# A change to a kernel

A Trainium2 kernel in Tile. Each change is traced through the code before it is run; then its result is given, and at the end why.

## The inputs

From the reference program:

~~~python
D_MODEL = 2048
BATCH = 1
SEQ = 1024
DEPTH = 1
PLE_DIM = 256
ATTN_WIDTH = D_MODEL // 2
POOL_WIDTH = D_MODEL - ATTN_WIDTH
HEAD_DIM = 64
N_HEADS = ATTN_WIDTH // HEAD_DIM
N_KV_HEADS = max(1, N_HEADS // 8)
KV_GROUP = N_HEADS // N_KV_HEADS
WINDOW = 128
BLOCK = WINDOW
POOL_WINDOWS = (2, 4, 8, 16)
N_POOL_GROUPS = len(POOL_WINDOWS)
POOL_GROUP_DIM = POOL_WIDTH // N_POOL_GROUPS
REL_BUCKETS = 32
REL_MAX_DIST = 128
LN_EPS = 1e-5
DEEPNORM_ALPHA = (2.0 * DEPTH) ** 0.25
DEEPNORM_BETA = (8.0 * DEPTH) ** -0.25
Q_COLS = N_HEADS * HEAD_DIM
KV_COLS = N_KV_HEADS * HEAD_DIM
SPLIT_SIZES = (Q_COLS, KV_COLS, KV_COLS, ATTN_WIDTH, POOL_WIDTH, POOL_WIDTH)
SPLIT_POINTS = tuple(int(c) for c in np.cumsum(SPLIT_SIZES)[:-1])
IN_COLS = int(sum(SPLIT_SIZES))
kernel_name = "hymba_swa_sink_pool_deepnorm"
_drawn_inputs = setup_inputs
def setup_inputs(seed: int = 0) -> dict:
    key = jax.random.key(seed)
    ks = jax.random.split(key, 14)
    f32 = jnp.float32
    x = jax.random.normal(ks[0], (BATCH, SEQ, D_MODEL), f32)
    p = jax.random.normal(ks[1], (DEPTH, BATCH, SEQ, PLE_DIM), f32)
    w_in = jax.random.normal(ks[2], (DEPTH, D_MODEL, IN_COLS), f32) * D_MODEL ** -0.5
    b_in = jax.random.normal(ks[3], (DEPTH, IN_COLS), f32) * 0.02
    w_out = jax.random.normal(ks[4], (DEPTH, D_MODEL, D_MODEL), f32) * (D_MODEL ** -0.5 * DEEPNORM_BETA)
    attn_sinks = jax.random.normal(ks[5], (DEPTH, N_HEADS), f32) * 0.5
    rel_bias = jax.random.normal(ks[6], (REL_BUCKETS, N_HEADS), f32) * 0.1
    w_pool = jax.random.normal(ks[7], (DEPTH, N_POOL_GROUPS, POOL_GROUP_DIM, POOL_GROUP_DIM), f32) * POOL_GROUP_DIM ** -0.5
    pool_scale = 1.0 + 0.1 * jax.random.normal(ks[8], (DEPTH, POOL_WIDTH), f32)
    w_ple = jax.random.normal(ks[9], (DEPTH, PLE_DIM, D_MODEL), f32) * PLE_DIM ** -0.5
    w_gate_ple = jax.random.normal(ks[10], (DEPTH, D_MODEL, D_MODEL), f32) * D_MODEL ** -0.5
    ln_gain = 1.0 + 0.02 * jax.random.normal(ks[11], (DEPTH, D_MODEL), f32)
    ln_bias = 0.02 * jax.random.normal(ks[12], (DEPTH, D_MODEL), f32)
    return {"x": x, "p": p, "w_in": w_in, "b_in": b_in, "w_out": w_out,
            "attn_sinks": attn_sinks, "rel_bias": rel_bias, "w_pool": w_pool,
            "pool_scale": pool_scale, "w_ple": w_ple, "w_gate_ple": w_gate_ple,
            "ln_gain": ln_gain, "ln_bias": ln_bias}
def setup_inputs(seed=0):
    import zlib
    import numpy as np
    out = dict(_drawn_inputs(seed))
    spreads = {}
    factors = {'b_in': 8.0,
     'attn_sinks': 61.315,
     'rel_bias': 26.333,
     'pool_scale': 3.58,
     'ln_gain': 8.44,
     'ln_bias': 8.442}
    for name, (base, spread) in spreads.items():
        noise = np.random.default_rng([zlib.crc32(name.encode()), seed]).standard_normal(out[name].shape)
        drawn = base * np.exp(spread * noise) if base else spread * noise
        out[name] = __import__('jax').numpy.asarray(drawn.astype(out[name].dtype))
    for name, factor in factors.items():
        out[name] = (out[name] * factor).astype(out[name].dtype)
    return out
~~~

## The kernel

This version passes the check below.

~~~python
from contextlib import ExitStack
import numpy as np
import concourse.bass as bass
import concourse.tile as tile
from concourse import mybir
from concourse.masks import make_identity
F32 = mybir.dt.float32
F32R = mybir.dt.float32r
AF = mybir.ActivationFunctionType
ALU = mybir.AluOpType
PSUM = bass.MemoryType.PSUM
P = 128
T = 512
D = 2048
NB = 16
ALPHA = 2.0 ** 0.25
EPS = 1e-5
NEG = -1e30
Q0, KB, VB, GA0, U0, GP0 = 0, 8, 9, 10, 18, 26
C_BIN, C_PS, C_G, C_B, C_SINK, C_HEAD, C_N = 0, 34, 42, 58, 74, 138, 202
class Layer:
    def __init__(self, ctx, tc, x, p, win, wgate, wout, wple, wpool, cst, rel, out):
        self.tc, self.nc = tc, tc.nc
        self.x, self.p, self.wple, self.wpool, self.rel, self.out = x, p, wple, wpool, rel, out
        pool = lambda n, b, **k: ctx.enter_context(tc.tile_pool(name=n, bufs=b, **k))
        self.fix = pool("fix", 1)
        self.wraw = pool("wraw", 4)
        self.wsp = pool("wsp", 3)
        self.slots = pool("slots", 42)
        self.sm = pool("sm", 4)
        self.ps = pool("ps", 1, space=PSUM)
        self.stream = []
        for h in range(2):
            src = []
            first = [KB, VB, Q0] if h == 0 else [KB, VB]
            src += [(win, b, k) for k in range(2) for b in first]
            for j in range(8):
                if j or len(first) == 2:
                    src += [(win, Q0 + j, k) for k in range(2)]
                src += [(wgate, 2 * j + i, k) for i in range(2) for k in range(2)]
            src += [(win, GA0 + j, k) for j in range(8) for k in range(2)]
            src += [(wout, j, 0) for j in range(NB)]
            src += [(win, U0 + j, k) for j in range(8) for k in range(2)]
            src += [(win, GP0 + j, k) for j in range(8) for k in range(2)]
            src += [(wout, j, 1) for j in range(NB)]
            self.stream += src
        self.keep = {len(self.stream) - NB + j: (self.fix, f"xh{j}", f"xl{j}") for j in range(8)}
        self.keep[2] = (self.fix, "ehi", "elo")
        self.stream += [(wout, j, 1) for j in range(8, NB)]
        self.raw, self.unit = {}, {}
        self.n_dma = self.n_split = self.n_used = 0
        self.clock = 0
        self.todo = {}
        self.n = 0
        nc = self.nc
        self.cst = self.fix.tile([P, C_N], F32, name="cst")
        self.cst_src = cst
        self.xt = {}
    def name(self, s):
        self.n += 1
        return f"{s}_{self.n}"
    def slot(self, dt=F32):
        return self.slots.tile([P, T + 16], dt, name=self.name("s"), tag="s")
    def small(self, w):
        return self.sm.tile([P, 16], F32, name=self.name("m"), tag="m")[:, :w]
    def bank(self, tag, bufs, shape=(P, T)):
        return self.ps.tile(list(shape), F32, name=self.name(tag), tag=tag, bufs=bufs)
    def c(self, i, n=1):
        return self.cst[:, i : i + n]
    def tt(self, out, a, b, op, eng=None):
        (eng or self.nc.vector).tensor_tensor(out=out, in0=a, in1=b, op=op)
    def ident_act(self, out, a, bias=0.0, scale=1.0):
        self.nc.scalar.activation(out, a, AF.Identity, bias=bias, scale=scale)
    def lo(self, out, a, hi, eng=None):
        self.tt(out, a, hi.bitcast(F32), ALU.subtract, eng)
    def after(self, n, fn):
        self.todo.setdefault(self.clock + n, []).append(fn)
    def tick(self):
        self.clock += 1
        for fn in self.todo.pop(self.clock, []):
            fn()
    def drain(self):
        while self.todo:
            self.tick()
    def load_to(self, n):
        while self.n_dma < min(n, len(self.stream)):
            w, b, k = self.stream[self.n_dma]
            r = self.wraw.tile([P, 1024], F32, name=self.name("raw"), tag="raw")
            self.nc.sync.dma_start(out=r, in_=w[b, k])
            self.raw[self.n_dma] = r
            self.n_dma += 1
    def split_to(self, n):
        while self.n_split < min(n, len(self.stream)):
            self.load_to(self.n_split + 1)
            r = self.raw.pop(self.n_split)
            self.unit[self.n_split] = self.split_unit(r, self.keep.get(self.n_split))
            self.n_split += 1
    def split_unit(self, r, place=None, parts=1):
        pool, *tags = place or (self.wsp, "whi", "wlo")
        hi, lo = (pool.tile([P, 1024], F32R, name=self.name(t), tag=t) for t in tags)
        n = 1024 // parts
        for i in range(parts):
            f = slice(i * n, i * n + n)
            self.nc.scalar.copy(out=hi[:, f], in_=r[:, f])
            self.lo(lo[:, f], r[:, f], hi[:, f])
        return hi, lo
    def next_unit(self):
        k = self.n_used
        self.n_used += 1
        self.split_to(k + 3)
        self.load_to(k + 5)
        return self.unit.pop(k)
    def mm3(self, ps, w, x, start, stop):
        (wh, wl), (xh, xl) = w, x
        mm = self.nc.tensor.matmul
        mm(ps, wh, xh, start=start, stop=False)
        mm(ps, wh, xl, start=False, stop=False)
        mm(ps, wl, xh, start=False, stop=stop)
    def project(self, xs, units=2, nblk=1):
        outs = [self.bank(*(("mm", 3) if i < 2 else ("pv", 1))) for i in range(nblk)]
        for u in range(units):
            ws = [self.next_unit() for _ in range(nblk)]
            for k in range(8):
                for o, (wh, wl) in zip(outs, ws):
                    s = slice(k * P, (k + 1) * P)
                    kt = u * 8 + k
                    self.mm3(o, (wh[:, s], wl[:, s]), xs[kt], kt == 0, kt == 8 * units - 1)
                if k * nblk // 4 != (k * nblk + nblk) // 4:
                    self.tick()
        return outs
    def load_x(self, h, u):
        r = self.wraw.tile([P, 2, T], F32, name=self.name("xraw"), tag="raw")
        self.nc.sync.dma_start(out=r, in_=self.x[h, u])
        return r
    def split_x(self, r, u):
        hi = self.fix.tile([P, 2, T], F32R, name=self.name("xh"), tag=f"xh{u}")
        lo = self.fix.tile([P, 2, T], F32R, name=self.name("xl"), tag=f"xl{u}")
        self.nc.scalar.copy(out=hi, in_=r)
        self.lo(lo, r, hi)
        for k in range(2):
            self.xt[2 * u + k] = (hi[:, k, :], lo[:, k, :])
    def split_slots(self, src, eng=None):
        hi, lo = self.slot(F32R), self.slot(F32R)
        self.nc.scalar.copy(out=hi[:, :T], in_=src)
        self.lo(lo[:, :T], src, hi[:, :T], eng)
        return hi[:, :T], lo[:, :T]
    def keys(self, h, kps, vps):
        nc = self.nc
        if h:
            for t in self.ks:
                nc.scalar.copy(out=t[:, 0:P], in_=t[:, T : T + P].bitcast(F32))
            nc.scalar.copy(out=self.vs[:, 0], in_=self.vs[:, 4].bitcast(F32))
        kf = self.slot()
        self.ident_act(kf[:, :T], kps, self.c(C_BIN + KB))
        for g in range(2):
            s = slice(64 * g, 64 * g + 64)
            kh, kl = self.ks[2 * g], self.ks[2 * g + 1]
            for d in range(2):
                o = slice(64 * d, 64 * d + 64)
                nc.scalar.copy(out=kh[o, P : P + T], in_=kf[s, :T])
            for d in range(2):
                o = slice(64 * d, 64 * d + 64)
                if o == s:
                    self.lo(kl[o, P : P + T], kf[s, :T], kh[s, P : P + T])
            o = slice(64 - 64 * g, 128 - 64 * g)
            self.lo(kl[o, P : P + T], kf[s, :T], kh[s, P : P + T])
        vf = self.slot()
        self.ident_act(vf[:, :T], vps, self.c(C_BIN + VB))
        def tv():
            ps = self.bank("tr", 2, (P, 4, 2, 64))
            for b in range(4):
                nc.tensor.transpose(ps[:, b].rearrange("p g d -> p (g d)"), vf[:, b * P : (b + 1) * P], self.ident)
            hi = self.vs[:, 1:5, :, 0:64]
            nc.scalar.copy(out=hi, in_=ps)
            self.lo(self.vs[:, 1:5, :, 64:128], ps, hi)
        self.after(1, tv)
    def heads(self, h, j, qps):
        nc, g = self.nc, j // 4
        rq = self.slot()
        self.ident_act(rq[:, :T], qps, self.b8[:, j : j + 1], 0.125)
        qs = [self.slot(F32R), self.slot(F32R)]
        a, b = slice(0, 64), slice(64, 128)
        nc.scalar.copy(out=qs[0][a, :T], in_=rq[a, :T])
        self.lo(qs[0][b, :T], rq[a, :T], qs[0][a, :T])
        nc.scalar.copy(out=qs[1][b, :T], in_=rq[b, :T])
        self.lo(qs[1][a, :T], rq[b, :T], qs[1][b, :T])
        bias = self.slot()
        bias = bias[:, :T].rearrange("p (e k) -> p e k", e=2)
        nc.sync.dma_start(out=bias, in_=self.rel[j])
        kh, kl = self.ks[2 * g], self.ks[2 * g + 1]
        st = self.sm.tile([P, 64], F32, name=self.name("st"), tag="st", bufs=3)
        mx, neg, sk, den, rec = (st[:, 8 * i : 8 * i + 8] for i in range(5))
        sc = [self.slot() for _ in range(4)]
        sc = [s[:, :T].rearrange("p (e k) -> p e k", e=2) for s in sc]
        pt = {}
        pre = self.slot()
        pv = {}
        def k0(bq):
            return P if h == 0 and bq == 0 else 0
        def score(bq):
            ps = self.bank("sc", 2, (P, 2, 256))
            z = k0(bq)
            for e in range(2):
                q = qs[e][:, bq * P : (bq + 1) * P]
                for i, kk in enumerate((kh, kl)):
                    nc.tensor.matmul(ps[:, e, z:], q, kk[:, bq * P + z : bq * P + 256], start=i == 0, stop=i == 1)
            for e in range(2):
                nc.vector.tensor_tensor_reduce(
                    out=sc[bq][:, e, z:], in0=ps[:, e, z:], in1=bias[:, e, z:], op0=ALU.add, op1=ALU.max, scale=1.0,
                    scalar=self.c(C_SINK + 8 * j + 2 * bq + e), accum_out=mx[:, 2 * bq + e : 2 * bq + e + 1])
        def shift():
            nc.vector.tensor_scalar(out=neg, in0=mx, scalar1=-1.0, scalar2=None, op0=ALU.mult)
            self.tt(sk, self.c(C_SINK + 8 * j, 8), neg, ALU.add)
            nc.scalar.activation(sk, sk, AF.Exp)
        def softmax(bq):
            z, h2 = k0(bq), slice(2 * bq, 2 * bq + 2)
            for e in range(2):
                i = 2 * bq + e
                nc.scalar.activation(sc[bq][:, e, z:], sc[bq][:, e, z:], AF.Exp, bias=neg[:, i : i + 1],
                                     accum_out=den[:, i : i + 1])
            self.tt(den[:, h2], den[:, h2], sk[:, h2], ALU.add)
            nc.vector.reciprocal(out=rec[:, h2], in_=den[:, h2])
            old, cur = sc[bq][:, :, 0:P], sc[bq][:, :, P:]
            if z == 0:
                self.tt(cur, old, cur, ALU.add, nc.gpsimd)
            for e in range(2):
                i = 2 * bq + e
                nc.gpsimd.tensor_scalar(out=cur[:, e], in0=cur[:, e], scalar1=rec[:, i : i + 1],
                                        scalar2=1.0, op0=ALU.mult, op1=ALU.mult)
        def trans(bq):
            if bq % 2 == 0:
                pt[0] = self.bank("tr", 2)
            ps = pt[0]
            for e in range(2):
                o = (2 * (bq % 2) + e) * P
                nc.tensor.transpose(ps[:, o : o + P], sc[bq][:, e, P:], self.ident)
            if bq % 2 == 0:
                return
            hi, lo = self.slot(), self.slot()
            nc.scalar.copy(out=hi.bitcast(F32R)[:, :T], in_=ps)
            self.tt(lo[:, :T], ps, hi[:, :T], ALU.subtract)
            for i, a in enumerate((hi, lo)):
                for side in range(2):
                    o = self.slot(F32R)
                    a4, o4 = (t[:, :T].rearrange("p (c q) -> p c q", c=4) for t in (a, o))
                    sign = 1 if side else -1
                    nc.gpsimd.affine_select(out=o4, in_=a4, pattern=[[0, 4], [sign, P]], compare_op=ALU.is_ge, fill=0.0,
                                            base=0 if side else -1, channel_multiplier=-sign)
                    pt[bq // 2, side, i] = o
        def value(bq):
            if bq % 2 == 0:
                pv[0] = self.bank("pv", 1, (P, 2, 2, P))
            ps = pv[0]
            z = k0(bq) // P
            o = 256 * (bq % 2)
            ms = [(s, i) for s in range(z, 2) for i in range(2)]
            for s, i in ms:
                nc.tensor.matmul(ps[:, bq % 2], self.vs[:, bq + s, g, :], pt[bq // 2, s, i][:, o : o + 256],
                                 start=(s, i) == ms[0], stop=(s, i) == ms[-1])
            if bq % 2 == 1:
                low = self.slot()
                low = low[0:64, :T].rearrange("p (b e q) -> p b e q", b=2, e=2)
                nc.scalar.copy(out=low, in_=ps[64:128])
                f = slice((bq - 1) * P, (bq + 1) * P)
                for e in range(2):
                    o = pre[64 * e : 64 * e + 64, f].rearrange("p (b q) -> p b q", b=2)
                    self.tt(o, ps[0:64, :, e], low[:, :, e], ALU.add)
        for bq in range(4):
            self.after(2 + bq, lambda bq=bq: score(bq))
        self.after(5, shift)
        for bq in range(4):
            self.after(6 + bq // 2, lambda bq=bq: softmax(bq))
            self.after(8 + 2 * (bq // 2), lambda bq=bq: trans(bq))
            self.after(11 + bq, lambda bq=bq: value(bq))
        return pre[:, :T]
    def pool_u(self, h, j, ps):
        nc, g = self.nc, j // 2
        w = 2 << g
        u = self.slot()
        if h == 0:
            nc.gpsimd.memset(u[:, 0:16], 0.0)
        else:
            nc.gpsimd.tensor_copy(out=u[:, 0:16], in_=self.tail[:, j])
        self.ident_act(u[:, 16:], ps, self.c(C_BIN + U0 + j))
        if h == 0:
            nc.gpsimd.tensor_copy(out=self.tail[:, j], in_=u[:, T : T + 16])
        cur, d, first = u, 1, 1
        while d < w:
            nxt = self.slot()
            end = 2 * d == w
            f = 16 if end else first
            self.tt(nxt[:, f:], cur[:, f:], cur[:, f - d : T + 16 - d], ALU.add, nc.gpsimd)
            cur, d = nxt, 2 * d
            first = first + d
        if h == 0:
            self.tt(cur[:, 16 : 16 + 16], cur[:, 16 : 16 + 16], self.c(C_HEAD + 16 * g, 16), ALU.mult, nc.gpsimd)
        df = self.slot()
        nc.vector.scalar_tensor_tensor(out=df[:, :T], in0=cur[:, 16:], scalar=1.0 / w, in1=u[:, 16:],
                                       op0=ALU.mult, op1=ALU.subtract)
        return self.split_slots(df[:, :T])
    def mix(self, g, diffs, wp):
        pres = []
        wh, wl = wp
        for e in range(2):
            ps = self.bank("tr", 2)
            for k in range(2):
                w = tuple(t.rearrange("p (g k d) -> p g k d", g=2, k=2)[:, g % 2, k, e * P : (e + 1) * P] for t in (wh, wl))
                self.mm3(ps, w, diffs[k], k == 0, k == 1)
            o = self.slot()
            self.ident_act(o[:, :T], ps, 0.0, self.c(C_PS + 2 * g + e))
            pres.append(o[:, :T])
        return pres
    def extra(self, src):
        r = self.wraw.tile([P, 1024], F32, name=self.name("raw"), tag="raw")
        self.nc.sync.dma_start(out=r, in_=src)
        hi = self.fix.tile([P, 1024], F32R, name=self.name("ehi"), tag="ehi")
        lo = self.fix.tile([P, 1024], F32R, name=self.name("elo"), tag="elo")
        self.nc.scalar.copy(out=hi, in_=r)
        self.lo(lo, r, hi)
        return hi, lo
    def gated(self, pre, ps, col, parts=1):
        sg, hi, lo = self.slot(), self.slot(F32R), self.slot(F32R)
        n = T // parts
        for i in range(parts):
            f = slice(i * n, i * n + n)
            self.nc.scalar.activation(sg[:, f], ps[:, f], AF.Silu, bias=self.c(C_BIN + col))
            self.tt(sg[:, f], sg[:, f], pre[:, f], ALU.mult, self.nc.gpsimd if parts == 1 else None)
            self.nc.scalar.copy(out=hi[:, f], in_=sg[:, f])
            self.lo(lo[:, f], sg[:, f], hi[:, f])
        return hi[:, :T], lo[:, :T]
    def embed(self, xs, j, wp, pp):
        nc = self.nc
        ps, = self.project(xs)
        pl = self.bank("sc", 2)
        for k in range(2):
            self.mm3(pl, tuple(t[:, j % 4, k] for t in wp), pp[k], k == 0, k == 1)
        sg, xx = self.slot()[:, :T], self.slot()[:, :T]
        self.tt(xx, xs[j][0].bitcast(F32), xs[j][1].bitcast(F32), ALU.add, nc.gpsimd)
        nc.scalar.activation(sg, ps, AF.Sigmoid)
        self.tt(sg, sg, pl, ALU.mult)
        nc.vector.scalar_tensor_tensor(out=xx, in0=xx, scalar=ALPHA, in1=sg, op0=ALU.mult, op1=ALU.add)
        return xx
    def norm_begin(self, cols, r, order):
        f = cols
        self.ln = dict(n=f.stop - f.start, f=f, d={}, first=[], s=None, todo=[r[j][:, f] for j in order])
    def norm_lower(self, upto, eng):
        L = self.ln
        for d in L["todo"][L["done"] : upto]:
            self.tt(d, d, L["s"], ALU.subtract, eng)
        L["done"] = max(upto, L["done"])
    def norm_add(self, r, j, ps, last=False):
        L, n, nc = self.ln, self.ln["n"], self.nc
        d = r[j][:, L["f"]]
        self.tt(d, d, ps, ALU.add)
        L["d"][j] = d
        if L["s"] is None:
            L["first"].append(d)
            k = len(L["first"])
            if k == 2:
                L["sum"] = self.slot()[:, :n]
                self.tt(L["sum"], L["first"][0], d, ALU.add, nc.gpsimd)
            elif 2 < k <= 4:
                self.tt(L["sum"], L["sum"], d, ALU.add, nc.gpsimd)
            return
        self.norm_lower(len(L["d"]) + 2, nc.gpsimd)
        self.tt(L["sum"], L["sum"], d, ALU.add)
        self.norm_square(d, nc.vector if last else nc.gpsimd)
    def norm_square(self, d, eng):
        L, n = self.ln, self.ln["n"]
        q = self.slot()[:, :n]
        self.nc.scalar.activation(q, d, AF.Square)
        if "sq" not in L:
            L["sq"] = q
        else:
            self.tt(L["sq"], L["sq"], q, ALU.add, eng)
    def norm_shift(self):
        nc, L, n = self.nc, self.ln, self.ln["n"]
        ps = self.bank("sc", 2)[:, :n]
        nc.tensor.matmul(ps, self.ones4, L["sum"], start=True, stop=True)
        sh = self.slot()[:, :n]
        nc.scalar.copy(out=sh, in_=ps)
        L["s"] = sh
        nc.vector.scalar_tensor_tensor(out=L["sum"], in0=sh, scalar=-4.0, in1=L["sum"], op0=ALU.mult, op1=ALU.add)
        k = L["done"] = len(L["first"])
        self.norm_lower(k + 2, nc.vector)
        for i, d in enumerate(L["first"]):
            self.tt(d, d, sh, ALU.subtract)
            if i >= 4:
                self.tt(L["sum"], L["sum"], d, ALU.add)
            self.norm_square(d, nc.gpsimd)
    def norm_stats(self, L):
        nc, n = self.nc, L["n"] // P
        ps = self.bank("sc", 2, (P, 8))
        for i, a in enumerate((L["sum"], L["sq"])):
            for b in range(n):
                nc.tensor.matmul(ps[:, 4 * i + b : 4 * i + b + 1], a[:, b * P : (b + 1) * P], self.onecol,
                                 start=True, stop=True)
        st = self.sm.tile([P, 64], F32, name=self.name("st"), tag="st", bufs=3)
        mu, eq, msq, var, rstd, nmr = (st[:, 4 * i : 4 * i + n] for i in range(6))
        nc.vector.tensor_copy(out=mu, in_=ps[:, 0:n])
        self.tt(msq, mu, mu, ALU.mult)
        nc.vector.tensor_copy(out=eq, in_=ps[:, 4 : 4 + n])
        nc.vector.scalar_tensor_tensor(out=var, in0=eq, scalar=EPS, in1=msq, op0=ALU.add, op1=ALU.subtract)
        self.tt(rstd, var, self.mhalf[:, :n], ALU.pow, nc.gpsimd)
        nc.vector.scalar_tensor_tensor(out=nmr, in0=mu, scalar=-1.0, in1=rstd, op0=ALU.mult, op1=ALU.mult)
        for i, a in enumerate((rstd, nmr)):
            dg = self.slot()[:, : n * P].rearrange("p (b t) -> p b t", b=n)
            for b in range(n):
                if i == 0:
                    nc.vector.tensor_scalar(out=dg[:, b], in0=self.ident, scalar1=a[:, b : b + 1], scalar2=None, op0=ALU.mult)
                else:
                    nc.scalar.activation(dg[:, b], self.ident, AF.Copy, scale=a[:, b : b + 1])
            ps = self.bank("sc", 2)[:, : n * P]
            nc.tensor.matmul(ps, self.ones, dg.rearrange("p b t -> p (b t)"), start=True, stop=True)
            L["ab"[i]] = ps
    def norm_evac(self, L, which="ab"):
        for i in which:
            o = self.slot()[:, : L["n"]]
            self.nc.scalar.copy(out=o, in_=L[i])
            L[i] = o
    def norm_out(self, L, h, j, eng):
        nc, n = self.nc, L["n"]
        d = L["d"].pop(j)
        self.tt(d, d, L["a"], ALU.mult)
        self.tt(d, d, L["b"], ALU.add, eng)
        self.ident_act(d, d, self.c(C_B + j), self.c(C_G + j))
        (nc.sync if h else nc.scalar).dma_start(out=self.out[h, j, :, L["f"]], in_=d)
    def run(self):
        nc, tc = self.nc, self.tc
        fix = self.fix
        warm = fix.tile([P, 256], F32R, name="warm", tag="xl7")
        nc.vector.memset(warm.bitcast(F32), 0.0)
        wps = self.bank("tr", 2)[:, :256]
        for i in range(14):
            nc.tensor.matmul(wps, warm[:, :P], warm, start=True, stop=True)
        head = [self.wraw.tile([P, 1024], F32, name=self.name("raw"), tag="raw") for _ in range(2)]
        x0 = self.wraw.tile([P, 2, T], F32, name=self.name("xraw"), tag="raw")
        ld = nc.sync.dma_start
        for c in range(2):
            s = slice(512 * c, 512 * c + 512)
            for i in range(2):
                w, b, k = self.stream[i]
                ld(out=head[i][:, s], in_=w[b, k][:, s])
                if i == 0:
                    ld(out=x0[:, c], in_=self.x[0, 0, :, c])
        w, b, k = self.stream[2]
        xh = fix.tile([P, 2, T], F32R, name=self.name("xh"), tag="xh0")
        xl = fix.tile([P, 2, T], F32R, name=self.name("xl"), tag="xl0")
        self.n_dma = self.n_split = 2
        self.unit[0] = tuple(self.wsp.tile([P, 1024], F32R, name=self.name(t), tag=t) for t in ("whi", "wlo"))
        self.unit[1] = tuple(self.wsp.tile([P, 1024], F32R, name=self.name(t), tag=t) for t in ("whi", "wlo"))
        for c in range(2):
            f = slice(512 * c, 512 * c + 512)
            for i in range(2):
                hi, lo = self.unit[i]
                nc.scalar.copy(out=hi[:, f], in_=head[i][:, f])
                if i == 0:
                    nc.vector.tensor_copy(out=xh[:, c], in_=x0[:, c])
                    self.lo(xl[:, c], x0[:, c], xh[:, c])
                self.lo(lo[:, f], head[i][:, f], hi[:, f])
        for k in range(2):
            self.xt[k] = (xh[:, k, :], xl[:, k, :])
        self.split_to(3)
        nc.sync.dma_start(out=self.cst, in_=self.cst_src)
        for u in range(1, 8):
            self.split_x(self.load_x(0, u), u)
        self.ident = fix.tile([P, P], F32, name="ident")
        make_identity(nc, self.ident)
        self.ones4 = fix.tile([P, P], F32, name="ones4")
        nc.gpsimd.memset(self.ones4, 1.0 / 512)
        self.ones = fix.tile([P, P], F32, name="ones")
        nc.gpsimd.memset(self.ones, 1.0)
        self.onecol = fix.tile([P, 1], F32, name="onecol")
        nc.gpsimd.memset(self.onecol, 1.0 / D)
        self.mhalf = fix.tile([P, 4], F32, name="mhalf")
        nc.gpsimd.memset(self.mhalf, -0.5)
        self.b8 = fix.tile([P, 8], F32, name="b8")
        nc.gpsimd.tensor_scalar(out=self.b8, in0=self.c(C_BIN, 8), scalar1=0.125, scalar2=1.0, op0=ALU.mult, op1=ALU.mult)
        self.ks = [fix.tile([P, T + P], F32R, name=f"ks{i}") for i in range(4)]
        self.vs = fix.tile([P, 5, 2, P], F32R, name="vs")
        self.tail = fix.tile([P, 8, 16], F32, name="tail")
        for h in range(2):
            self.half(h)
        self.drain()
    def half(self, h):
        nc = self.nc
        xs = [self.xt[k] for k in range(NB)]
        kps, vps, *qps = self.project(xs, nblk=2 if h else 3)
        self.keys(h, kps, vps)
        pr = self.wraw.tile([P, 2, T], F32, name=self.name("praw"), tag="raw")
        nc.sync.dma_start(out=pr, in_=self.p[h])
        pp = [self.split_slots(pr[:, k, :]) for k in range(2)]
        pa, r = [], []
        for j in range(8):
            pa.append(self.heads(h, j, (qps or self.project(xs)).pop()))
            if j % 2 == 0:
                wp = [t.rearrange("p (b k m) -> p b k m", b=4, k=2) for t in self.extra(self.wple[j // 2])]
            for i in range(2 * j, 2 * j + 2):
                r.append(self.embed(xs, i, wp, pp))
        cc = []
        for j in range(8):
            ps, = self.project(xs)
            cc.append(self.gated(pa[j], ps, GA0 + j, 1 + j // 7))
        for j in range(NB):
            ps, = self.project(cc, units=1)
            self.tt(r[j], r[j], ps, ALU.add)
        pm, dl = [], []
        for j in range(8):
            if j % 4 == 0:
                wp = self.extra(self.wpool[j // 4])
            ps, = self.project(xs)
            dl.append(self.pool_u(h, j, ps))
            if j % 2:
                self.after(7, lambda g=j // 2, d=tuple(dl[-2:]), wp=wp: pm.extend(self.mix(g, d, wp)))
        cc = []
        while len(pm) < 0:
            self.tick()
        for j in range(8):
            ps, = self.project(xs)
            cc.append(self.gated(pm[j], ps, GP0 + j, 1 + j // 7))
        order = list(range(NB))
        if h == 0:
            self.norm_begin(slice(0, T), r, order)
            for i, j in enumerate(order):
                if j % 2 == 0:
                    self.split_x(self.load_x(1, j // 2), j // 2)
                ps, = self.project(cc, units=1)
                self.norm_add(r, j, ps)
                if i == 3:
                    self.after(2, self.norm_shift)
            L = self.ln
            self.after(4, lambda: self.norm_stats(L))
            self.after(5, lambda: self.norm_evac(L))
            for j in range(NB):
                self.after(6 + j // 2, lambda j=j: self.norm_out(L, 0, j, nc.gpsimd if j % 2 else nc.vector))
            return
        kept = {}
        for half in range(2):
            f = slice(256 * half, 256 * half + 256)
            if half:
                order = [j + 8 * k for j in range(8) for k in range(2)]
            self.norm_begin(f, r, order)
            for i, j in enumerate(order):
                w = kept[j] if half and j < 8 else self.next_unit()
                if not half and j < 8:
                    kept[j] = w
                ps = self.bank(*(("mm", 3) if i % 5 < 3 else ("tr", 2)))[:, :256]
                for k in range(8):
                    s = slice(k * P, (k + 1) * P)
                    self.mm3(ps, (w[0][:, s], w[1][:, s]), tuple(c[:, f] for c in cc[k]), k == 0, k == 7)
                self.norm_add(r, j, ps, last=half and i >= 14)
                if i == 3:
                    self.after(2, self.norm_shift)
                self.tick()
            L = self.ln
            if half == 0:
                self.after(3, lambda L=L: self.norm_stats(L))
                self.after(4, lambda L=L: self.norm_evac(L))
                for j in range(NB):
                    self.after(5 + j // 2, lambda j=j, L=L: self.norm_out(L, 1, j, nc.gpsimd if j % 3 else nc.vector))
            else:
                self.drain()
                self.norm_stats(L)
                self.norm_evac(L, "b")
                for j in range(NB):
                    self.norm_out(L, 1, j, nc.gpsimd if j % 3 else nc.vector)
def _bucket(d):
    large = 16 + (np.log(np.float32(max(d, 1)) / np.float32(16)) / np.float32(np.log(8.0)) * np.float32(16)).astype(np.int32)
    return d if d < 16 else min(int(large), 31)
def _blocks(w):
    return np.ascontiguousarray(w.reshape(2, 8, P, -1, P).transpose(3, 0, 2, 1, 4)).reshape(-1, 2, P, 1024)
def _layout(x, p, w_in, b_in, w_out, attn_sinks, rel_bias, w_pool, pool_scale, w_ple, w_gate_ple, ln_gain, ln_bias):
    a = {}
    a["x"] = x[0].reshape(2, T, 8, 2, P).transpose(0, 2, 4, 3, 1)
    a["p"] = p[0, 0].reshape(2, T, 2, P).transpose(0, 3, 2, 1)
    a["win"] = _blocks(w_in[0])
    a["wgate"] = _blocks(w_gate_ple[0])
    a["wout"] = _blocks(w_out[0])
    a["wple"] = w_ple[0].reshape(2, P, 4, 4, P).transpose(2, 1, 3, 0, 4).reshape(4, P, 1024)
    a["wpool"] = w_pool[0].reshape(2, 2, 2, P, 256).transpose(0, 3, 1, 2, 4).reshape(2, P, 1024)
    head = np.ones((4, 16), np.float32)
    for g in range(4):
        w = 2 << g
        head[g, : w - 1] = [w / (t + 1) for t in range(w - 1)]
    sinks = np.broadcast_to(attn_sinks[0].reshape(8, 1, 2), (8, 4, 2)).reshape(1, 64)
    a["cst"] = np.concatenate([
        b_in[0].reshape(-1, P).T, pool_scale[0].reshape(-1, P).T, ln_gain[0].reshape(-1, P).T,
        ln_bias[0].reshape(-1, P).T, np.broadcast_to(sinks, (P, 64)), np.broadcast_to(head.reshape(1, 64), (P, 64))], axis=1)
    row = np.full((16, 383), NEG, np.float32)
    row[:, 128:256] = rel_bias[[_bucket(d) for d in range(127, -1, -1)]].T
    rel = np.stack([row[:, 127 - q : 383 - q] for q in range(P)])
    a["rel"] = rel.reshape(P, 8, 2, 256).transpose(1, 0, 2, 3)
    return {k: np.ascontiguousarray(v) for k, v in a.items()}
def build(nc, tc, a, out):
    with ExitStack() as ctx:
        Layer(ctx, tc, a["x"], a["p"], a["win"], a["wgate"], a["wout"], a["wple"], a["wpool"], a["cst"], a["rel"], out).run()
def kernel(**inputs):
    import concourse.bacc as _bacc
    from concourse.bass_utils import run_bass_kernel_spmd as _run
    arrays = _layout(**{k: np.asarray(v) for k, v in inputs.items()})
    nc = _bacc.Bacc("TRN2", target_bir_lowering=False, num_devices=1, dynamic_dma_scratch_size=1024)
    a = {k: nc.dram_tensor(f"in_{k}", v.shape, F32, kind="ExternalInput").ap() for k, v in arrays.items()}
    out = nc.dram_tensor("out_0", (2, NB, P, T), F32, kind="ExternalOutput").ap()
    with tile.TileContext(nc) as tc:
        build(nc, tc, a, out)
    r = _run(nc, [{f"in_{k}": v for k, v in arrays.items()}], core_ids=[0])
    o = r.results[0]["out_0"]
    return np.ascontiguousarray(o.transpose(0, 3, 1, 2)).reshape(1, 1024, D)
~~~

## The check

Each version is built for the chip and then run in the instruction-level simulator with its race detector on. The run must end, and the outputs must be finite and agree with the reference within bounds. A version can fail by a data race, a semaphore race, a deadlock, NaN or inf, wrong values, a read of memory that it has not written, or a refusal by the build. The simulator fills memory that was never written with NaN and refuses most reads of bytes that still belong to an earlier tile. Tile gives a tile its slot at its first write; tiles of one tag take their slots in the order in which the code first writes them, while other ready work may be reordered; a deadlock over slots is found when the kernel is built.

## Change 1, to the kernel above

~~~diff
--- before.py
+++ after.py
@@ -25,19 +25,19 @@
         pool = lambda n, b, **k: ctx.enter_context(tc.tile_pool(name=n, bufs=b, **k))
         self.fix = pool("fix", 1)
         self.wraw = pool("wraw", 4)
-        self.wsp = pool("wsp", 3)
-        self.slots = pool("slots", 42)
+        self.wsp = pool("wsp", 4)
+        self.slots = pool("slots", 38)
         self.sm = pool("sm", 4)
         self.ps = pool("ps", 1, space=PSUM)
         self.stream = []
         for h in range(2):
             src = []
-            first = [KB, VB, Q0] if h == 0 else [KB, VB]
-            src += [(win, b, k) for k in range(2) for b in first]
+            first = [(win, KB), (win, VB)] + ([] if h else [(win, Q0), (wgate, 0)])
+            src += [(w, b, k) for k in range(2) for w, b in first]
             for j in range(8):
-                if j or len(first) == 2:
+                if j or h:
                     src += [(win, Q0 + j, k) for k in range(2)]
-                src += [(wgate, 2 * j + i, k) for i in range(2) for k in range(2)]
+                src += [(wgate, 2 * j + i, k) for i in range(2) for k in range(2) if h or j or i]
             src += [(win, GA0 + j, k) for j in range(8) for k in range(2)]
             src += [(wout, j, 0) for j in range(NB)]
             src += [(win, U0 + j, k) for j in range(8) for k in range(2)]
@@ -117,7 +117,7 @@
         mm(ps, wh, xl, start=False, stop=False)
         mm(ps, wl, xh, start=False, stop=stop)
     def project(self, xs, units=2, nblk=1):
-        outs = [self.bank(*(("mm", 3) if i < 2 else ("pv", 1))) for i in range(nblk)]
+        outs = [self.bank(*(("mm", 3) if i < 2 else ("pv", 1) if i == 2 else ("tr", 2))) for i in range(nblk)]
         for u in range(units):
             ws = [self.next_unit() for _ in range(nblk)]
             for k in range(8):
@@ -265,13 +265,14 @@
                 for e in range(2):
                     o = pre[64 * e : 64 * e + 64, f].rearrange("p (b q) -> p b q", b=2)
                     self.tt(o, ps[0:64, :, e], low[:, :, e], ALU.add)
+        t = 1 if h == 0 and j == 0 else 0
         for bq in range(4):
-            self.after(2 + bq, lambda bq=bq: score(bq))
-        self.after(5, shift)
+            self.after(t + 2 + bq, lambda bq=bq: score(bq))
+        self.after(t + 5, shift)
         for bq in range(4):
-            self.after(6 + bq // 2, lambda bq=bq: softmax(bq))
-            self.after(8 + 2 * (bq // 2), lambda bq=bq: trans(bq))
-            self.after(11 + bq, lambda bq=bq: value(bq))
+            self.after(t + 6 + bq // 2, lambda bq=bq: softmax(bq))
+            self.after(t + 8 + 2 * (bq // 2), lambda bq=bq: trans(bq))
+            self.after(t + 11 + bq, lambda bq=bq: value(bq))
         return pre[:, :T]
     def pool_u(self, h, j, ps):
         nc, g = self.nc, j // 2
@@ -328,9 +329,8 @@
             self.nc.scalar.copy(out=hi[:, f], in_=sg[:, f])
             self.lo(lo[:, f], sg[:, f], hi[:, f])
         return hi[:, :T], lo[:, :T]
-    def embed(self, xs, j, wp, pp):
+    def embed(self, xs, j, ps, wp, pp):
         nc = self.nc
-        ps, = self.project(xs)
         pl = self.bank("sc", 2)
         for k in range(2):
             self.mm3(pl, tuple(t[:, j % 4, k] for t in wp), pp[k], k == 0, k == 1)
@@ -376,7 +376,9 @@
     def norm_shift(self):
         nc, L, n = self.nc, self.ln, self.ln["n"]
         ps = self.bank("sc", 2)[:, :n]
-        nc.tensor.matmul(ps, self.ones4, L["sum"], start=True, stop=True)
+        m4 = self.slot(F32R)[:, :n]
+        nc.scalar.copy(out=m4, in_=L["sum"])
+        nc.tensor.matmul(ps, self.ones4, m4, start=True, stop=True)
         sh = self.slot()[:, :n]
         nc.scalar.copy(out=sh, in_=ps)
         L["s"] = sh
@@ -388,43 +390,63 @@
             if i >= 4:
                 self.tt(L["sum"], L["sum"], d, ALU.add)
             self.norm_square(d, nc.gpsimd)
-    def norm_stats(self, L):
-        nc, n = self.nc, L["n"] // P
-        ps = self.bank("sc", 2, (P, 8))
+    def norm_mean(self, L):
+        nc, n = self.nc, L["n"]
+        L["m"] = self.bank("sc", 2)[:, :n]
+        nc.tensor.matmul(L["m"], self.mean, L["sum"], start=True, stop=True)
+        n //= P
+        ps = self.bank("pv", 1, (P, 8))
         for i, a in enumerate((L["sum"], L["sq"])):
             for b in range(n):
-                nc.tensor.matmul(ps[:, 4 * i + b : 4 * i + b + 1], a[:, b * P : (b + 1) * P], self.onecol,
+                nc.tensor.matmul(ps[:, n * i + b : n * i + b + 1], a[:, b * P : (b + 1) * P], self.mean[:, 0:1],
                                  start=True, stop=True)
+        self.norm_evac(L, "m", "ms")
         st = self.sm.tile([P, 64], F32, name=self.name("st"), tag="st", bufs=3)
-        mu, eq, msq, var, rstd, nmr = (st[:, 4 * i : 4 * i + n] for i in range(6))
-        nc.vector.tensor_copy(out=mu, in_=ps[:, 0:n])
-        self.tt(msq, mu, mu, ALU.mult)
-        nc.vector.tensor_copy(out=eq, in_=ps[:, 4 : 4 + n])
-        nc.vector.scalar_tensor_tensor(out=var, in0=eq, scalar=EPS, in1=msq, op0=ALU.add, op1=ALU.subtract)
-        self.tt(rstd, var, self.mhalf[:, :n], ALU.pow, nc.gpsimd)
-        nc.vector.scalar_tensor_tensor(out=nmr, in0=mu, scalar=-1.0, in1=rstd, op0=ALU.mult, op1=ALU.mult)
-        for i, a in enumerate((rstd, nmr)):
-            dg = self.slot()[:, : n * P].rearrange("p (b t) -> p b t", b=n)
-            for b in range(n):
-                if i == 0:
-                    nc.vector.tensor_scalar(out=dg[:, b], in0=self.ident, scalar1=a[:, b : b + 1], scalar2=None, op0=ALU.mult)
-                else:
-                    nc.scalar.activation(dg[:, b], self.ident, AF.Copy, scale=a[:, b : b + 1])
-            ps = self.bank("sc", 2)[:, : n * P]
-            nc.tensor.matmul(ps, self.ones, dg.rearrange("p b t -> p (b t)"), start=True, stop=True)
-            L["ab"[i]] = ps
-    def norm_evac(self, L, which="ab"):
-        for i in which:
-            o = self.slot()[:, : L["n"]]
-            self.nc.scalar.copy(out=o, in_=L[i])
-            L[i] = o
-    def norm_out(self, L, h, j, eng):
+        mom, msq, var, L["rstd"] = st[:, : 2 * n], st[:, 8 : 8 + n], st[:, 16 : 16 + n], st[:, 24 : 24 + n]
+        nc.vector.tensor_copy(out=mom, in_=ps[:, : 2 * n])
+        self.tt(msq, mom[:, :n], mom[:, :n], ALU.mult)
+        nc.vector.scalar_tensor_tensor(out=var, in0=mom[:, n:], scalar=EPS, in1=msq, op0=ALU.add, op1=ALU.subtract)
+        self.tt(L["rstd"], var, self.mhalf[:, :n], ALU.pow, nc.gpsimd)
+    def norm_scale(self, L):
+        nc, n = self.nc, L["n"] // P
+        dg = self.slot()[:, : n * P].rearrange("p (b t) -> p b t", b=n)
+        for b in range(n):
+            if b % 2:
+                nc.scalar.activation(dg[:, b], self.ident, AF.Copy, scale=L["rstd"][:, b : b + 1])
+            else:
+                nc.vector.tensor_scalar(out=dg[:, b], in0=self.ident, scalar1=L["rstd"][:, b : b + 1], scalar2=None,
+                                        op0=ALU.mult)
+        L["a"] = self.bank("sc", 2)[:, : L["n"]]
+        nc.tensor.matmul(L["a"], self.ones, dg.rearrange("p b t -> p (b t)"), start=True, stop=True)
+    def norm_evac(self, L, k, to):
+        o = self.slot()[:, : L["n"]]
+        self.nc.scalar.copy(out=o, in_=L[k])
+        L[to] = o
+    def norm_center(self, L, j, pool):
+        d = L["d"][j]
+        self.tt(d, d, L["ms" if pool else "m"], ALU.subtract, self.nc.gpsimd if pool else None)
+    def norm_out(self, L, h, j, act=True):
         nc, n = self.nc, L["n"]
         d = L["d"].pop(j)
         self.tt(d, d, L["a"], ALU.mult)
-        self.tt(d, d, L["b"], ALU.add, eng)
-        self.ident_act(d, d, self.c(C_B + j), self.c(C_G + j))
-        (nc.sync if h else nc.scalar).dma_start(out=self.out[h, j, :, L["f"]], in_=d)
+        k = T // n
+        if j % k == 0:
+            L["y"] = self.slot()[:, :T].rearrange("p (k n) -> p k n", k=k) if k > 1 else d.rearrange("p (k n) -> p k n", k=1)
+        y = L["y"][:, j % k]
+        if act:
+            self.ident_act(y, d, self.c(C_B + j), self.c(C_G + j))
+        else:
+            nc.vector.tensor_scalar(out=y, in0=d, scalar1=self.c(C_G + j), scalar2=self.c(C_B + j), op0=ALU.mult, op1=ALU.add)
+        if j % k == k - 1:
+            o = self.out[h, j - k + 1 : j + 1, :, L["f"]].rearrange("k p n -> p k n")
+            (nc.sync if h else nc.scalar).dma_start(out=o, in_=L["y"])
+    def norm_later(self, L, h, t):
+        self.after(t, lambda: self.norm_mean(L))
+        self.after(t + 1, lambda: self.norm_scale(L))
+        self.after(t + 2, lambda: self.norm_evac(L, "a", "a"))
+        for j in range(NB):
+            self.after(t + 1 + j // 2, lambda j=j: self.norm_center(L, j, True))
+            self.after(t + 3 + j // 2, lambda j=j: self.norm_out(L, h, j))
     def run(self):
         nc, tc = self.nc, self.tc
         fix = self.fix
@@ -433,45 +455,49 @@
         wps = self.bank("tr", 2)[:, :256]
         for i in range(14):
             nc.tensor.matmul(wps, warm[:, :P], warm, start=True, stop=True)
-        head = [self.wraw.tile([P, 1024], F32, name=self.name("raw"), tag="raw") for _ in range(2)]
-        x0 = self.wraw.tile([P, 2, T], F32, name=self.name("xraw"), tag="raw")
-        ld = nc.sync.dma_start
-        for c in range(2):
-            s = slice(512 * c, 512 * c + 512)
-            for i in range(2):
-                w, b, k = self.stream[i]
-                ld(out=head[i][:, s], in_=w[b, k][:, s])
-                if i == 0:
-                    ld(out=x0[:, c], in_=self.x[0, 0, :, c])
-        w, b, k = self.stream[2]
-        xh = fix.tile([P, 2, T], F32R, name=self.name("xh"), tag="xh0")
-        xl = fix.tile([P, 2, T], F32R, name=self.name("xl"), tag="xl0")
-        self.n_dma = self.n_split = 2
-        self.unit[0] = tuple(self.wsp.tile([P, 1024], F32R, name=self.name(t), tag=t) for t in ("whi", "wlo"))
-        self.unit[1] = tuple(self.wsp.tile([P, 1024], F32R, name=self.name(t), tag=t) for t in ("whi", "wlo"))
-        for c in range(2):
-            f = slice(512 * c, 512 * c + 512)
-            for i in range(2):
-                hi, lo = self.unit[i]
-                nc.scalar.copy(out=hi[:, f], in_=head[i][:, f])
-                if i == 0:
-                    nc.vector.tensor_copy(out=xh[:, c], in_=x0[:, c])
-                    self.lo(xl[:, c], x0[:, c], xh[:, c])
-                self.lo(lo[:, f], head[i][:, f], hi[:, f])
-        for k in range(2):
-            self.xt[k] = (xh[:, k, :], xl[:, k, :])
-        self.split_to(3)
+        raws = [self.wraw.tile([P, 1024], F32, name=self.name("raw"), tag="raw") for _ in range(4)]
+        for i in range(4):
+            pool, *tags = self.keep.get(i) or (self.wsp, "whi", "wlo")
+            self.unit[i] = tuple(pool.tile([P, 1024], F32R, name=self.name(t), tag=t) for t in tags)
+        self.n_dma = self.n_split = 4
+        for c in range(4):
+            x2 = [self.slot()[:, :T] for _ in range(2)]
+            f = slice(256 * c, 256 * c + 256)
+            order = ["x0", 0, 1, "x1", 2, 3] if c == 0 else ["x0", "x1", 0, 1, 2, 3]
+            for o in order:
+                if isinstance(o, int):
+                    w, b, k = self.stream[o]
+                    nc.sync.dma_start(out=raws[o][:, f], in_=w[b, k][:, f])
+                else:
+                    k = int(o[1])
+                    nc.sync.dma_start(out=x2[k], in_=self.x[0, c, :, k])
+            xh, xl = (fix.tile([P, 2, T], F32R, name=self.name(t), tag=f"{t}{c}") for t in ("xh", "xl"))
+            for o in order:
+                if isinstance(o, int):
+                    hi, lo = self.unit[o]
+                    nc.scalar.copy(out=hi[:, f], in_=raws[o][:, f])
+                    self.lo(lo[:, f], raws[o][:, f], hi[:, f])
+                else:
+                    k = int(o[1])
+                    if c == 0:
+                        nc.vector.tensor_copy(out=xh[:, k], in_=x2[k])
+                    else:
+                        nc.scalar.copy(out=xh[:, k], in_=x2[k])
+                    self.lo(xl[:, k], x2[k], xh[:, k])
+                    self.xt[2 * c + k] = (xh[:, k, :], xl[:, k, :])
+        self.split_x(self.load_x(0, 4), 4)
+        self.split_to(5)
         nc.sync.dma_start(out=self.cst, in_=self.cst_src)
-        for u in range(1, 8):
+        for u in range(5, 8):
             self.split_x(self.load_x(0, u), u)
         self.ident = fix.tile([P, P], F32, name="ident")
         make_identity(nc, self.ident)
-        self.ones4 = fix.tile([P, P], F32, name="ones4")
-        nc.gpsimd.memset(self.ones4, 1.0 / 512)
+        self.ones4 = fix.tile([P, P], F32R, name="ones4")
+        nc.gpsimd.memset(self.ones4.bitcast(F32), 1.0 / 512)
         self.ones = fix.tile([P, P], F32, name="ones")
         nc.gpsimd.memset(self.ones, 1.0)
-        self.onecol = fix.tile([P, 1], F32, name="onecol")
-        nc.gpsimd.memset(self.onecol, 1.0 / D)
+        self.mean = fix.tile([P, P], F32, name="mean")
+        nc.gpsimd.memset(self.mean, 1.0 / D)
         self.mhalf = fix.tile([P, 4], F32, name="mhalf")
         nc.gpsimd.memset(self.mhalf, -0.5)
         self.b8 = fix.tile([P, 8], F32, name="b8")
@@ -485,18 +511,19 @@
     def half(self, h):
         nc = self.nc
         xs = [self.xt[k] for k in range(NB)]
-        kps, vps, *qps = self.project(xs, nblk=2 if h else 3)
+        kps, vps, *early = self.project(xs, nblk=2 if h else 4)
         self.keys(h, kps, vps)
         pr = self.wraw.tile([P, 2, T], F32, name=self.name("praw"), tag="raw")
         nc.sync.dma_start(out=pr, in_=self.p[h])
         pp = [self.split_slots(pr[:, k, :]) for k in range(2)]
         pa, r = [], []
         for j in range(8):
-            pa.append(self.heads(h, j, (qps or self.project(xs)).pop()))
+            pa.append(self.heads(h, j, (early or self.project(xs)).pop(0)))
             if j % 2 == 0:
                 wp = [t.rearrange("p (b k m) -> p b k m", b=4, k=2) for t in self.extra(self.wple[j // 2])]
             for i in range(2 * j, 2 * j + 2):
-                r.append(self.embed(xs, i, wp, pp))
+                ps = (early or self.project(xs)).pop(0)
+                r.append(self.embed(xs, i, ps, wp, pp))
         cc = []
         for j in range(8):
             ps, = self.project(xs)
@@ -528,11 +555,7 @@
                 self.norm_add(r, j, ps)
                 if i == 3:
                     self.after(2, self.norm_shift)
-            L = self.ln
-            self.after(4, lambda: self.norm_stats(L))
-            self.after(5, lambda: self.norm_evac(L))
-            for j in range(NB):
-                self.after(6 + j // 2, lambda j=j: self.norm_out(L, 0, j, nc.gpsimd if j % 2 else nc.vector))
+            self.norm_later(self.ln, h, 4)
             return
         kept = {}
         for half in range(2):
@@ -540,30 +563,41 @@
             if half:
                 order = [j + 8 * k for j in range(8) for k in range(2)]
             self.norm_begin(f, r, order)
+            ws, ps = {}, {}
             for i, j in enumerate(order):
                 w = kept[j] if half and j < 8 else self.next_unit()
                 if not half and j < 8:
                     kept[j] = w
-                ps = self.bank(*(("mm", 3) if i % 5 < 3 else ("tr", 2)))[:, :256]
-                for k in range(8):
-                    s = slice(k * P, (k + 1) * P)
-                    self.mm3(ps, (w[0][:, s], w[1][:, s]), tuple(c[:, f] for c in cc[k]), k == 0, k == 7)
-                self.norm_add(r, j, ps, last=half and i >= 14)
+                ws[j] = w
+                ps[j] = self.bank(*(("mm", 3) if i % 5 < 3 else ("tr", 2)))[:, :256]
+                todo = [(j, range(8))]
+                if not half and i < 3:
+                    todo = [(j, range(7))] + [(jj, [7]) for jj in order[: 3 * (i // 2)]]
+                for jj, ks in todo:
+                    for k in ks:
+                        s = slice(k * P, (k + 1) * P)
+                        self.mm3(ps[jj], tuple(t[:, s] for t in ws[jj]), tuple(c[:, f] for c in cc[k]), k == 0, k == 7)
+                if not half and i < 3:
+                    for jj in order[: 3 * (i // 2)]:
+                        self.norm_add(r, jj, ps[jj])
+                    self.tick()
+                    continue
+                ps = {j: ps[j]}
+                self.norm_add(r, j, ps[j], last=half and i >= 14)
                 if i == 3:
                     self.after(2, self.norm_shift)
                 self.tick()
             L = self.ln
             if half == 0:
-                self.after(3, lambda L=L: self.norm_stats(L))
-                self.after(4, lambda L=L: self.norm_evac(L))
-                for j in range(NB):
-                    self.after(5 + j // 2, lambda j=j, L=L: self.norm_out(L, 1, j, nc.gpsimd if j % 3 else nc.vector))
+                self.norm_later(L, h, 3)
             else:
                 self.drain()
-                self.norm_stats(L)
-                self.norm_evac(L, "b")
+                self.norm_mean(L)
                 for j in range(NB):
-                    self.norm_out(L, 1, j, nc.gpsimd if j % 3 else nc.vector)
+                    self.norm_center(L, j, j >= 8)
+                self.norm_scale(L)
+                for j in range(NB):
+                    self.norm_out(L, h, j, j % 5 != 4)
 def _bucket(d):
     large = 16 + (np.log(np.float32(max(d, 1)) / np.float32(16)) / np.float32(np.log(8.0)) * np.float32(16)).astype(np.int32)
     return d if d < 16 else min(int(large), 31)
~~~

### Trace

1. The diff, hunk by hunk.
- Pools: `wsp` 3→4, `slots` 42→38.
- Stream: (wgate,0) joins the first group of half 0.
- `project`: a fourth output in tag `tr`.
- `heads`: ticks shifted by `t`.
- `embed`: receives `ps`.
- `norm_shift`: F32R `m4` slot, F32R `ones4`.
- Norm tail: `norm_mean`, `norm_scale`, `norm_center`, `norm_out`, `norm_later`; banks `sc` and `pv`, a `y` slot.
- `run`: new head over four raws, x units 0..3 through slots; `mean` replaces `onecol`.
- `half`: the `early` list, three deferred k=7 accumulations, new final loop.

2. Space. One more `wsp` pair adds 8192 bytes; four slots of 528*4 = 2112 remove 8448; `mean` is 512 bytes instead of a small tile. Net growth is about 224 bytes with padding. Full sum: fix about 92064+480, `wraw` 16384, `wsp` 32768, slots 80256, `st` 768, near 222720. The Trainium skill's SBUF page gives 229376 active; less the 1024 scratch the kernel asks for, it fits with about 5.6 KB. Eight PSUM banks: 3+2+2+1, unchanged.

3. Does the stream order match its use? Half 0: units 0..3 are KB, VB, Q0, wg0 at k=0, units 4..7 the same at k=1. `project(nblk=4)` takes four per u. `heads` pops Q, `embed` 0 pops wg0, and j=0 leaves only i=1 in the stream, which `embed` 1 projects. Half 1: `early` is empty, `if j or h` supplies Q0, and `if h or j or i` supplies both gates. `keep[2]` still names unit 2, and the head honours it through `self.keep.get(i)`.

4. Can `wsp` lock? Units 0,1,3,4 take slots A..D. Unit 5 is split in `next_unit` for k=3 and waits for unit 0's matmuls, which need only units 0..3 and x units 0..3, all already written. At u=1, units 4,5,6,7 hold D,A,B,C; splits 8 and 9 wait on matmuls of 4 and 5, which need none of the later units. Raws 8,9 held plus 10,11 loading make four. `extra` and `praw` come after those splits. No cycle.

5. Head contents. x2 writes use `self.x[0, c, :, k]`, shape [128,512]; `xt[0..7]` come from c=0..3 and `load_x` 4..7 fills the rest. Column quarters of 256 cover all 1024 of each raw. `load_x(0,4)` reuses raws[0] after its last split. Every matmul operand is covered.

6. PSUM for the early outputs: mm, mm, pv, tr. No tick runs between `project` and `embed(0)`, so wg0 in `tr` is consumed before `tv` allocates the second `tr`. Q in `pv` is read by `rq` at once; `value` needs `pv` at tick 12 or later. Heads 1 now starts 8 ticks after heads 0: values 12..15 against 19..22, transposes 9,11 against 16. With `score(3)` and `shift` both at `t + 5`, the score closure was appended first. Order holds.

7. Are 38 slots enough in code order? Heads 7 at its tick 8: r 15, pp 4, pre 7, two sc, lo and four o: 33. At tick 12: 16+7+8+low+pre = 33. `gated` j=7: about 34. Half 0 norm: r 16 + cc 16 + sum + sh + sq + q = 36. Half 1 is tighter, so it is run by ticks.

8. Second column half, starting at clock c, base 32 (r and cc). Tick c+3: `norm_mean` holds old sum, old sq, ms and the new sum: 36. Tick c+4: ms, new sum, dg: 35. Tick c+5: `a` evacuated, then `norm_shift`: ms, a, sum, m4 = 36; m4 ends at its matmul before sh is written. Then ms, a, sum, sh, sq, and a transient q: 38. At c+6 `norm_add` again reaches 38 with q, which dies at its add; then `y` makes 38 and ends with the DMA of j=1 in the same tick. Is there a 39th? y and q are never alive together in code order, and old sh and sum are dead. Exactly 38 of 38, so every first write waits only on earlier code.

9. Statistics. `L["m"]` is `mean` (1/2048) against `sum`, both F32: the mean broadcast on all partitions. `pv` columns n*i+b are all written before `mom` reads 2n of them. Each is its own single matmul; the Trainium skill's PSUM page says start clears bits rather than data, so finished columns survive. var = E[sq]+EPS−mu², then pow −0.5. Output is (d−m)·rstd·g+b. Rounding `m4` to F32R alters only the shift, and the same `sh` is subtracted from every d and, times four, from the unrounded `sum`; the mean is taken afterwards, so it cancels.

10. Operands. `ones4` and `m4` are both F32R, the memset going through `bitcast(F32)` like `warm`. GpSimd uses `ms` in SBUF; the final loop's Vector work reads `m` or `a` from PSUM with one PSUM tensor each, and `m` plus `a` fill exactly the two `sc` banks. `norm_later` centres with `ms` only and evacuates `a` at t+2 before outputs at t+3, so `sc` is released. `pv` has no heads work pending then.

11. Deferred accumulation, i=0,1,2: three `mm` banks take k=0..6; at i=2, `order[:3]` gets k=7 on each, then three `norm_add` calls. Group starts clear separate banks. At i=3 the fourth add gives first=4, as the shift assumes. `ps = {j: ps[j]}` leaves what i=3 onward needs.

12. Output. For n=512, k=1: `y` is d itself. For n=256, j even makes `y`, j odd sends `self.out[h, j-1:j+1]` as p k n, matching [128,2,256]. Both halves of `y` are written before the DMA, which Tile orders.

13. Weighing: the riskiest place is the slot count in step 8, which touches 38 exactly and is closed by q ending at `self.tt(L["sq"], L["sq"], q, ALU.add, eng)` before `y` begins. No line was found that races, misreads or is refused. The forecast is a pass.

Verdict before the run: it passes the check (chance of passing: 82 in 100).

### Result

The version passed the check.

## Why change 1 passed

A near version read memory that it had not written, or went out of bounds:

~~~text
RuntimeError: Attempt to read data for sbuf tensor s_1026_6211 (id: 867) accessed memory that's potentially conflicting with
  - s_823_4937 (line 63, 
~~~

From that version to this one:

~~~diff
--- before.py
+++ after.py
@@ -420,6 +420,7 @@
         nc.tensor.matmul(L["a"], self.ones, dg.rearrange("p b t -> p (b t)"), start=True, stop=True)
     def norm_evac(self, L, k, to):
-        L[to] = self.slot()[:, : L["n"]]
-        self.nc.scalar.copy(out=L[to], in_=L[k])
+        o = self.slot()[:, : L["n"]]
+        self.nc.scalar.copy(out=o, in_=L[k])
+        L[to] = o
     def norm_center(self, L, j, pool):
         d = L["d"][j]
~~~

The place that the near version breaks is `self.norm_evac(L, "a", "a")` in `norm_later`, where source and destination are one dictionary key. `norm_scale` leaves the PSUM result in `L["a"]`. `norm_evac` takes a fresh slot as `o`, runs `self.nc.scalar.copy(out=o, in_=L[k])` while `L["a"]` still names the bank, and only then rebinds with `L[to] = o`.

The near version binds first, `L[to] = self.slot()[:, : L["n"]]`, so with `k == to` the copy `in_=L[k]` names the new slot itself. Nothing had written that tile, and the matmul result in PSUM was no longer named. Its message says a read of SBUF tensor `s_1026_6211` met memory potentially conflicting with `s_823_4937`. Likely the first is that new slot and the second an earlier tile of the same tag; the message does not name the instruction. The deciding rules are Python's order of evaluation, which is in the code, and the check's stated refusal of a read of bytes that still belong to an earlier tile.

The other call, `self.norm_evac(L, "m", "ms")`, uses two keys and is safe in either order. The last column block never evacuates `a`: its `norm_out` reads the bank directly.

On a chip. No chip run of this version is shown, and a pass in the simulator leaves that open.

The trace in hindsight. The forecast was right, but no step tested what the near version breaks. Step 8 ("`a` evacuated") and step 10 ("evacuates `a` at t+2 before outputs at t+3") take the evacuation as sound without asking whether equal keys make the copy read its own output. Step 13 puts the greatest risk in the slot count instead.



The space total is 222720 bytes against 228352. The slot peak is 32 + `ms`, `a`, `sum`, `sh`, `sq` and one of `q` or `y`, which is 38. The pass settles the doubts about slot deadlock, `wsp` reuse and the deferred k=7 accumulation as far as the check goes.

To carry over. When a change adds a helper that reads `L[k]` and rebinds `L[to]`, look for a call with equal keys, and check that the read is issued before the rebinding.
